# A change to a kernel

A Trainium2 kernel in raw Bass. Each change is traced through the code before it is run; then its result is given, and at the end why.

## The inputs

From the reference program:

~~~python
D_MODEL = 1024
BATCH = 1
SEQ = 1024
DEPTH = 1
DEC_BATCH = 8
DEC_SEQ = 4
PAST_LEN = 512
PAGE_SIZE = 128
NSA_HEADS = 8
NSA_KV_HEADS = 2
NSA_GROUP = NSA_HEADS // NSA_KV_HEADS
NSA_HEAD_DIM = 64
NSA_WIDTH = NSA_HEADS * NSA_HEAD_DIM
NSA_KV_WIDTH = NSA_KV_HEADS * NSA_HEAD_DIM
CMP_BLOCK = 32
CMP_STRIDE = 16
CMP_HIDDEN = 2 * NSA_HEAD_DIM
SEL_BLOCK = 64
SEL_TOPN = 16
WINDOW = 512
GLA_HEADS = 4
GLA_KEY_WIDTH = D_MODEL // 2
GLA_VAL_WIDTH = D_MODEL
GLA_DK = GLA_KEY_WIDTH // GLA_HEADS
GLA_DV = GLA_VAL_WIDTH // GLA_HEADS
GLA_GATE_RANK = 16
GLA_GATE_TAU = 16.0
GLA_CHUNK = 32
Q_BLOCK = 128
NORM_EPS = 1e-6
NEG_INF = -1e30
TINY = 1e-30
FORCE_BONUS = 1e4
IN_SIZES = (NSA_WIDTH, 6 * NSA_KV_WIDTH, 3 * NSA_HEADS, NSA_WIDTH, GLA_KEY_WIDTH, GLA_KEY_WIDTH, GLA_VAL_WIDTH, GLA_GATE_RANK, GLA_VAL_WIDTH, 2 * D_MODEL)
D_IN = NSA_WIDTH * 2 + 6 * NSA_KV_WIDTH + 3 * NSA_HEADS + 2 * GLA_KEY_WIDTH + 2 * GLA_VAL_WIDTH + GLA_GATE_RANK + 2 * D_MODEL
~~~

The reference program's inputs, by name, type and shape:

~~~text
x_prompt: float32 [1, 1024, 1024]
x_sample: float32 [8, 4, 1024]
cache_k_cmp: float32 [1, 40, 128, 2, 64]
cache_v_cmp: float32 [1, 40, 128, 2, 64]
cache_k_slc: float32 [1, 40, 128, 2, 64]
cache_v_slc: float32 [1, 40, 128, 2, 64]
cache_k_win: float32 [1, 8, 512, 2, 64]
cache_v_win: float32 [1, 8, 512, 2, 64]
state_gla: float32 [1, 8, 4, 128, 256]
page_table: int32 [8, 4]
norm_g: float32 [1, 1024]
w_in: float32 [1, 1024, 6952]
phi_k_pe: float32 [1, 32, 64]
phi_k_w1: float32 [1, 2048, 128]
phi_k_w2: float32 [1, 128, 64]
phi_v_pe: float32 [1, 32, 64]
phi_v_w1: float32 [1, 2048, 128]
phi_v_w2: float32 [1, 128, 64]
gla_alpha_up: float32 [1, 16, 512]
gla_alpha_b: float32 [1, 512]
gla_norm_g: float32 [1, 256]
w_branch_a: float32 [1, 512, 1024]
w_branch_b: float32 [1, 1024, 1024]
w_out: float32 [1, 1024, 1024]
final_norm_g: float32 [1024]
~~~

## The kernel

This version passes the check below. Parts that the changes do not touch are left out, as marked.

~~~python
from contextlib import ExitStack
import concourse.bass as bass
from concourse import mybir
F32 = mybir.dt.float32
FR = mybir.dt.float32r
I32 = mybir.dt.int32
ALU = mybir.AluOpType
ACT = mybir.ActivationFunctionType
AX = mybir.AxisListType.X
P = 128
D = 1024
KT = D // P
# ... lines 13 to 17 left out
TOK = SEQ + ST
# ... lines 19 to 36 left out
def hybrid_step(nc, a, outs):
# ... lines 38 to 47 left out
    def sem(name):
        if name not in sem_names:
            sem_names[name] = spare.pop() if spare else ctx.enter_context(
                nc.semaphore(name if stage == 0 else f"{name}_{stage}"))
        return sem_names[name]
# ... lines 53 to 68 left out
    with ctx:
        ps = ctx.enter_context(nc.psum_tensor("ps", [P, 8, 512], F32))
# ... lines 71 to 77 left out
        HH = 7232
# ... lines 79 to 126 left out
        def w_cols(src, c0, n=P):
            return [(slice(0, P), 0, n, src.rearrange("(k p) c -> p k c", p=P)[:, :, c0:c0 + n])]
        def w_pair(c0, r):
            return [(slice(0, P), HD * g, HD, vin[:, :, c0 + 256 * g + HD * r:c0 + 256 * g + HD * r + HD])
# ... lines 131 to 134 left out
        tiles = [Tile("key", j, w_cols(w_in, C_KV + P * c)) for j, c in enumerate((0, 1, 2, 4, 3, 5))]
        NKEY = len(tiles)
        tiles += [Tile("q", r, w_pair(C_Q, r)) for r in range(R)]
        tiles += [Tile("ga", 0, [(slice(0, P), 0, HD, vin[:, :, C_GATE:C_GATE + HD]),
                                 (slice(0, P), HD, RANK, vin[:, :, C_AL:C_AL + RANK])], m=HD + RANK)]
# ... lines 140 to 146 left out
        tiles += [Tile("mb", f, w_cols(w_in, C_MRG + D + P * f)) for f in range(KT)]
        spilled = {(t.kind, t.i): n for n, t in enumerate(tiles[FIRST:])}
# ... lines 149 to 160 left out
        class Ring:
# ... lines 162 to 195 left out
            def products_of(self, kind, c, n, bank, xH, xL, start, stop):
# ... lines 197 to 199 left out
                for k in range(t.kt):
                    mm = nc.tensor.matmul(ps[0:t.m, bank, 0:NF], w[:, c % 2, t.m * k:t.m * k + t.m], x[n][:, k, :],
                                          start=start and k == 0, stop=stop and k == t.kt - 1)
                return mm
            def products(self, c, n, bank, xH, xL, k0=0, k1=KT):
                t = self.tiles[c]
                for k in range(k0, min(k1, t.kt)):
                    for i, (w, x) in enumerate(((self.wH, xH), (self.wH, xL), (self.wL, xH))):
                        mm = nc.tensor.matmul(ps[0:t.m, bank, 0:NF], w[:, c % 2, t.m * k:t.m * k + t.m],
# ... lines 209 to 217 left out
        x_all = at("x_all", [P, TILES, D], REST + 51456)
# ... lines 219 to 221 left out
        junk1 = at("junk1", [P, D], REST + 92416)
        grow1 = at("grow1", [1, D], REST + 101152)
# ... lines 224 to 250 left out
        def bias_rows(dve, link, kv):
# ... lines 252 to 254 left out
            for s in range(16):
# ... lines 256 to 258 left out
                else:
                    ins = nc.vector.scalar_tensor_tensor(out=bsumw[:, :], in0=w1[:, s, :], scalar=col, in1=bsumw[:, :],
                                                         op0=ALU.mult, op1=ALU.add)
# ... lines 262 to 289 left out
        def tiles_by(u):
            c, n, t, bank = unit_of(u)
# ... lines 292 to 300 left out
        def pe_units(pe, count=1):
            for u in units("pe", count):
                c, n, t, bank = unit_of(u)
# ... lines 304 to 309 left out
                ring.products(c, n, bank, hH, hL).then_inc(sem("u_done"), 1)
        def act_units(act, count=1, weights=True):
            for u in units("act", count):
                c, n, t, bank = unit_of(u)
# ... lines 314 to 316 left out
                nc.scalar.activation(stg[:, u % NSTG, :], ps[:, bank, 0:NF], func,
# ... lines 318 to 320 left out
        def dve_units(dve, count=1, weights=True):
            for u in units("dve", count):
                c, n, t, bank = unit_of(u)
                if t.kind in ("za", "zb"):
                    dve.wait_ge(sem("f_act"), u + 1)
                    z, x = stg[:, u % NSTG, :], ps[:, bank, 0:NF]
# ... lines 327 to 334 left out
        def sp_units(sp, count=1):
            for u in units("sp", count):
                c, n, t, bank = unit_of(u)
# ... lines 338 to 344 left out
        nth_turned = {t: n for n, t in enumerate((0, 1, 2, 3, 4, 5, 6, 8, 7), 1)}
# ... lines 346 to 362 left out
                mm.then_inc(sem("xT_done"), 1)
# ... lines 364 to 388 left out
                pe.wait_ge(sem("h_high"), 3)
# ... lines 390 to 403 left out
                pe.wait_ge(sem("h_high"), 6)
# ... lines 405 to 447 left out
        def _(pool):
# ... lines 449 to 476 left out
            for v, name in enumerate(("phi_k_pe", "phi_v_pe")):
# ... lines 478 to 488 left out
        def _(dve):
# ... lines 490 to 503 left out
                dve.wait_ge(sem("h_high"), nth_turned[t])
# ... lines 505 to 529 left out
            for q in range(NPAGES):
                rr = slice(32 * q, 32 * q + 32)
# ... lines 532 to 534 left out
                link(nc.vector.tensor_tensor(idx[rr, :], idx[rr, :], pbase[rr, :].to_broadcast([32, DB]), ALU.add))
# ... lines 536 to 554 left out
        def _(act):
            def squares(i):
                for t in range(*norm_groups[i]):
# ... lines 558 to 561 left out
                    nc.scalar.activation(junk1[0:n, 0:D], x_all[0:n, t, :], ACT.Square,
                                         accum_out=ssq[0:n, t:t + 1]).then_inc(sem("squares"), 1)
            def root(i):
                t0, t1 = norm_groups[i]
                act.wait_ge(sem("squares"), t1)
                nc.scalar.activation(rstd[:, t0:t1], ssq[:, t0:t1], ACT.Sqrt, bias=eps_col, scale=1.0 / D)\
                    .then_inc(sem("sd_ready"), 1)
            def high_of_h(t):
                act.wait_ge(sem("xT_done"), nth_turned[t])
                for x, c, w, off in pieces(t):
                    ins = nc.scalar.activation(hH[x][:, :, c:c + w], xT_of(t)[:, :, off:off + w], ACT.Copy)
                ins.then_inc(sem("h_high"), 1)
# ... lines 574 to 604 left out
            for c in range(FIRST):
# ... lines 606 to 612 left out
                if t.kind == "ga":
# ... lines 614 to 616 left out
                    continue
# ... lines 618 to 632 left out
        def _(sp):
# ... lines 634 to 647 left out
            def store_tokens():
                for j, (pd, sd) in enumerate(((p_kc, s_kc), (p_vc, s_vc), (p_ks, s_ks), (p_kw, s_kw),
# ... lines 650 to 685 left out
        def _(pe):
# ... lines 687 to 698 left out
            def hidden(st):
# ... lines 700 to 707 left out
                for s in range(16):
                    wH, wL = w1H[s // 8][:, s % 8, :], w1L[:, s, :]
                    c0 = ROW * (4 * (s % 2) + s // 2 % 4) + s // 8
                    for i, (w, x) in enumerate(((wH, xH), (wH, xL), (wL, xH))):
# ... lines 712 to 776 left out
        def keys_of(copy, eng, par, kv):
            if kv == 1:
                eng.wait_ge(sem("hid_done"), 1)
            for g in range(G):
                for i, n in enumerate((ROW, ROW - 1)):
# ... lines 782 to 797 left out
        def _(dve):
# ... lines 799 to 822 left out
            def row_tables():
# ... lines 824 to 832 left out
                link(nc.vector.tensor_scalar(hi, hi, -1, 126, ALU.mult, ALU.add))
                link(nc.vector.tensor_scalar(si, hi, 23, None, ALU.logical_shift_left))
                link(nc.vector.tensor_copy(sl_row, zcol[:, 2:3]))
                link(nc.vector.tensor_scalar(zcb, zcb, t_row, sl_row, ALU.add, ALU.mult))
# ... lines 837 to 861 left out
            for g in range(G):
                rows = slice(HD * g, HD * g + HD)
# ... lines 864 to 879 left out
            for g in range(G):
                rows = slice(HD * g, HD * g + NCP)
                c = slice(HD * g, HD * g + HD)
# ... lines 883 to 886 left out
        def _(act):
# ... lines 888 to 903 left out
            def activations(st):
# ... lines 905 to 912 left out
                for src, c0, n in spans:
                    for i, func in enumerate((ACT.Identity, ACT.Sigmoid)):
# ... lines 915 to 1059 left out
        S = at("S", [P, 3, DV], 146112)
# ... lines 1061 to 1073 left out
        mixH = at("mixH", [P, KT, TOK], HH, FR)
        ta_at = [99008] + [140864 + 4 * TOK * f for f in range(4)] + [119872 + 4 * TOK * f for f in range(3)]
        ta = [at(f"ta{f}", [P, TOK], ta_at[f]) for f in range(KT)]
        mixL = [at(f"mixL{f}", [P, TOK], ta_at[f], FR) for f in range(KT)]
# ... lines 1078 to 1082 left out
        woH = [at("woH0", [P, KT, 512], 82112, FR), at("woH1", [P, KT, 512], 44096, FR)]
        woL = [at("woL0", [P, KT, 512], 157920, FR), at("woL1", [P, KT, 512], 60480, FR)]
        xr = at("xr", [P, 3, D], 174816)
        yy = at("yy", [P, 3, D], 187104)
        fg = at("fg", [P, D], 199392)
        jk = at("jk", [P, D], 203488)
        fst = small[:, 136:160]
        mixS = at("mixS", [P, KT, 3 * ST], HH + 33792, FR)
        ysum = at("ysum", [ST, D], 132672)
# ... lines 1092 to 1095 left out
        merges = [Tile("wa", f, [(slice(HD * g, HD * g + HD), 0, P, wba[g, :, :, P * f:P * f + P]) for g in range(G)], kt=R)
# ... lines 1097 to 1106 left out
        pairs = [(6, 7), (0, 1), (2, 3), (4, 5)]
# ... lines 1108 to 1129 left out
        def wo_high(act, j):
            act.wait_ge(wo_sem(j), 16 if j in (5, 6) else 16 * min(j + 1, 6))
            nc.scalar.activation(woH[j // 4][:, :, P * (j % 4):P * (j % 4) + P],
                                 wo_raw(j).rearrange("p (k c) -> p k c", c=P), ACT.Copy).then_inc(sem("wo_high"), 1)
        def wo_low(dve, j):
            dve.wait_ge(sem("wo_high"), j + 1)
            c = slice(P * (j % 4), P * (j % 4) + P)
            nc.vector.tensor_tensor(woL[j // 4][:, :, c], wo_raw(j).rearrange("p (k c) -> p k c", c=P),
                                    woH[j // 4][:, :, c].bitcast(F32), ALU.subtract).then_inc(sem("wo_low"), 1)
# ... lines 1139 to 1175 left out
        def diagonal_products(h, t):
            i, bank, c0 = h % 2, t // 4, P * (t % 4)
            past = (qi[i][:, P * t + CH:P * t + P], Q1[i][:, t, :], Q2[i][:, t, :])
            for x in range(4):
                rows = slice(CH * x, CH * x + CH)
                here = slice(P * t + CH * x, P * t + CH * x + CH)
                if x < 3:
                    nc.tensor.matmul(ps[rows, bank, c0 + CH * (x + 1):c0 + P], ki[i][:, here], past[x],
                                     start=True, stop=True)
            for x in range(4):
                rows = slice(CH * x, CH * x + CH)
                here = slice(P * t + CH * x, P * t + CH * x + CH)
                mm = nc.tensor.matmul(ps[rows, bank, c0 + CH * x:c0 + CH * x + CH], ki[i][:, here], qd[i][:, here],
# ... lines 1189 to 1202 left out
        def turn_v(pe, h, p):
            bank, j = value_bank(h, p), turned_tile(h, p)
# ... lines 1205 to 1214 left out
            for f in range(2):
                if j < 4:
                    for t in range(2 * j, 2 * j + 2):
                        c0 = DV * (t % 2) + P * f
                        mm = nc.tensor.transpose(ps[:, bank, c0:c0 + P], gv_of(h)[:, f, P * t:P * t + P], ident[:, :])
                else:
                    for x in range(4):
                        mm = nc.tensor.matmul(ps[32 * x:32 * x + ST, bank, P * f:P * f + P], gv_of(h)[:, f, SEQ:TOK],
# ... lines 1223 to 1234 left out
        def sums(dve, h):
# ... lines 1236 to 1238 left out
            nc.vector.tensor_tensor_scan(bsum_of(h), resets[min(h, 2)][:, :], zl_of(h)[:, :], 0.0, ALU.mult, ALU.add)\
# ... lines 1240 to 1310 left out
        def turned(act, h, p):
            bank, j = value_bank(h, p), turned_tile(h, p)
# ... lines 1313 to 1315 left out
            if j < 4:
                ins = nc.scalar.activation(vh[h % 2][:, 2 * j:2 * j + 2, :],
                                           ps[:, bank, :].rearrange("p (t c) -> p t c", t=2), ACT.Copy)
            else:
                ins = nc.scalar.activation(vh[h % 2][:, PT, :], ps[:, bank, 0:DV], ACT.Copy)
# ... lines 1321 to 1335 left out
        def load_qk(sp, h):
# ... lines 1337 to 1339 left out
            for j, kind in enumerate(("gq", "gk")):
# ... lines 1341 to 1401 left out
        def _(pe):
# ... lines 1403 to 1437 left out
            def scores(m):
# ... lines 1439 to 1445 left out
                bank = 4 if upper(m) else 0
                for n, c, w, f in cuts[m]:
                    r, i, br = U[n]
                    k0 = first_key(n) + c
                    for g in range(G):
                        rows = slice(HD * g, HD * g + HD)
                        mm = nc.tensor.matmul(ps[:, bank + g, P * f:P * (f + w)], qT[rows, r, P * i:P * i + P],
# ... lines 1453 to 1498 left out
            def z_scores(u):
# ... lines 1500 to 1502 left out
                for b in range(NB):
                    rows = slice(32 * b, 32 * b + 32)
# ... lines 1505 to 1517 left out
            def z_values(u):
                gp, br = ZU[u]
                pe.wait_ge(sem("zPT_copied"), u + 1)
                if br == 2:
                    for b in range(NB):
                        rows = slice(32 * b, 32 * b + 32)
                        mm = nc.tensor.matmul(ps[rows, 3, 0:P], zPTc[0:NCS, gp, rows], vcs[:, NB * gp + b, :],
                                              start=True, stop=True)
                else:
                    n = PU.index(ZU[u])
                    pe.wait_ge(sem(f"vp_loaded{n % 2}"), 16 * NB * (n // 2 + 1))
                    for j in range(5):
                        for b in range(NB):
                            rows = slice(32 * b, 32 * b + 32)
# ... lines 1532 to 1616 left out
        def _(pool):
# ... lines 1618 to 1642 left out
            new = slice(PAST, NK)
            def first_biases():
# ... lines 1645 to 1649 left out
                link(nc.gpsimd.tensor_scalar(zx[:, :], zx[:, :], t_row, None, ALU.add))
                link(nc.gpsimd.tensor_scalar(zb[:, 0, :], zx[:, :], sl_row, None, ALU.mult))
                link(nc.gpsimd.tensor_scalar(zt_new[:, :], zx[:, new], 0.0, BIG, ALU.is_lt, ALU.mult))
                link(nc.gpsimd.tensor_tensor(zb[:, 0, new], zb[:, 0, new], zt_new[:, :], ALU.add))
                for gp in range(2):
                    link(nc.gpsimd.tensor_scalar(zt_new[:, :], bcols, float(-NB * gp), b_row, ALU.add, ALU.is_equal))
                    link(nc.gpsimd.tensor_scalar(zt_new[:, :], zt_new[:, :], -BIG, BIG, ALU.mult, ALU.add))
                    link(nc.gpsimd.tensor_tensor(znew[:, gp, :], zb[:, 0, new], zt_new[:, :], ALU.add))
                link(nc.gpsimd.tensor_scalar(zb[:, 1, :], zx[:, :], float(WIN), BIG, ALU.is_ge, ALU.mult))
                link(nc.gpsimd.tensor_tensor(zb[:, 1, :], zb[:, 1, :], zb[:, 0, :], ALU.add))
# ... lines 1660 to 1697 left out
        def _(dve):
# ... lines 1699 to 1702 left out
            def cmp_score(i):
# ... lines 1704 to 1708 left out
                nc.vector.tensor_tensor(t, ps[:, i % 2, :], cdist[:, i % 2, :], ALU.add).then_inc(sem("cmp_scored"), 1)
# ... lines 1710 to 1716 left out
            def cmp_weights(i):
# ... lines 1718 to 1725 left out
                link(nc.vector.tensor_reduce(l, v8(e), AX, ALU.add))
# ... lines 1727 to 1744 left out
            def score(m):
                for p in range(parts_to[m - 1] if m else 0, parts_to[m]):
# ... lines 1747 to 1759 left out
                    for g in range(G):
# ... lines 1761 to 1763 left out
                        nc.vector.tensor_tensor_reduce(
                            sP[:, g, P * (spot[n] + c):P * (spot[n] + c + w)], ps[:, 4 * upper(m) + g, P * f:P * (f + w)],
                            dist[:, b0:b0 + P * w], slope_of(r, g), 3e38 if c == 0 else low, ALU.add, ALU.min, low)\
# ... lines 1767 to 1784 left out
            def drain(j):
# ... lines 1786 to 1790 left out
                nc.vector.tensor_tensor(o, o, ps[:, 6 + j % 2, :], ALU.add).then_inc(sem("o_added"), 1)
            def decode_queries(r):
                dve.wait_ge(sem("Qb_zero"), 1)
                for g in range(G):
                    rows = slice(HD * g, HD * g + HD)
# ... lines 1796 to 1799 left out
            def z_score(u):
# ... lines 1801 to 1805 left out
                if br == 2:
                    nc.vector.tensor_tensor_reduce(zSc[:, gp, :], ps[:, 3, 0:NCS], zcb, 1.0, 3e38, ALU.add, ALU.min, low)\
# ... lines 1808 to 1810 left out
                link(nc.vector.tensor_tensor_reduce(zS[:, 0:PAST], ps[:, 3, :], zb[:, br, 0:PAST], 1.0, 3e38, ALU.add,
                                                    ALU.min, low))
                nc.vector.tensor_tensor_reduce(zS[:, PAST:NK], zN[:, 2 * gp + br, :], znew[:, gp, :], 1.0, low, ALU.add,
# ... lines 1814 to 1831 left out
            def output(u):
# ... lines 1833 to 1843 left out
                link(nc.vector.scalar_tensor_tensor(out=orow[:, gp, :], in0=ps[:, 3, 0:HD], scalar=w0,
                                                    in1=orow[:, gp, :], op0=ALU.mult, op1=ALU.add))
                nc.vector.scalar_tensor_tensor(out=orow[:, gp, :], in0=ps[:, 3, HD:P], scalar=w1,
                                               in1=orow[:, gp, :], op0=ALU.mult, op1=ALU.add)\
# ... lines 1848 to 1862 left out
            def head_part(t):
# ... lines 1864 to 1877 left out
                elif t == 15:
                    tail_sums(link, 0)
                    link(nc.vector.tensor_reduce(bmt4[:, :, :], own, AX, ALU.add))
                    link(nc.vector.tensor_reduce(bmt[:, :], bmt4[:, :, :], AX, ALU.add))
# ... lines 1882 to 2119 left out
        def _(pe):
            def core(h):
# ... lines 2122 to 2197 left out
                pe.wait_ge(sem("S0_loaded"), 16 * (h + 1))
                pe.wait_ge(sem("go_copied"), ncore * h + PT - 1)
                for q in range(2):
                    for x in range(4):
                        b = 4 * q + x
                        nc.tensor.matmul(ps[32 * x:32 * x + DS, 6, DV * q:DV * q + DV],
                                         qd[i][:, SEQ + DS * b:SEQ + DS * b + DS], state_of(h)[:, b, :],
                                         start=(q == 0), stop=False)
                pe.wait_ge(sem("sA_ready"), h + 1)
                pe.wait_ge(sem("go_copied"), ncore * h + PT)
                for q in range(2):
                    for x in range(4):
                        rows = slice(32 * x, 32 * x + ST)
                        mm = nc.tensor.matmul(ps[:, (3, 4, 5, 7)[x], DV * q:DV * q + DV], Km[rows, q, :], vh[i][rows, PT, :],
                                              start=True, stop=True)
                mm.then_inc(sem("su_done"), 1)
                for q in range(2):
                    for x in range(4):
                        b = 4 * q + x
                        mm = nc.tensor.matmul(ps[32 * x:32 * x + DS, 6, DV * q:DV * q + DV], ATs[:, DS * b:DS * b + DS],
                                              vh[i][0:ST, PT, :], start=False, stop=(q == 1))
                mm.then_inc(sem("go_done"), 1)
            for h in range(GH):
                core(h)
            def turn(p):
                f, j = divmod(p, 3)
                pe.wait_ge(sem("og_normed"), PT * (f // 2) + min(4 * j + 4, PT))
                if j == 2:
                    pe.wait_ge(sem("sample_normed"), f // 2 + 1)
                if p >= 2:
                    pe.wait_ge(sem("og_cut"), p - 1)
                for t in range(4 * j, min(4 * j + 4, TILES)):
                    n = rows_of(t)
                    mm = nc.tensor.transpose(ps[:, 6 + p % 2, P * (t % 4):P * (t % 4) + n],
                                             og[0:n, t, P * f:P * f + P], ident[0:n, 0:n])
                mm.then_inc(sem("ogT_done"), 1)
            def tile(c):
                t = merges[c]
                pe.wait_ge(sem("m_w_low"), c + 1)
                if c >= 2:
                    pe.wait_ge(sem("f_out"), c - 1)
                xH, xL = (thirds(x) for x in ((oH, oL) if t.kind == "wa" else (ogH, ogL)))
                pieces = [3 * f + j for f in turns[c] for j in range(3)] if t.kind == "wa" else []
                for n in range(3):
                    if c == 0 and n == 0:
                        mring.products(0, 0, 0, xH, xL, 0, R - 2)
                        for r in (R - 2, R - 1):
                            pe.wait_ge(sem("o_low"), r + 1)
                            mring.products(0, 0, 0, xH, xL, r, r + 1)
                        continue
                    if c == KT and n == 0:
                        pe.wait_ge(sem("og_low"), KT - 1)
                        mring.products(c, 0, 3 * (c % 2), xH, xL, 0, KT - 1)
                        pe.wait_ge(sem("og_low"), KT)
                        mring.products(c, 0, 3 * (c % 2), xH, xL, KT - 1, KT)
                        continue
                    mm = mring.products(c, n, 3 * (c % 2) + n, xH, xL)
                    if n == 2:
                        mm.then_inc(sem("m_f_done"), 1)
                    for p in pieces[len(pieces) * n // 3:len(pieces) * (n + 1) // 3]:
                        turn(p)
            pe.wait_ge(sem("o_low"), R - 2)
            tile(0)
            pe.wait_ge(sem("go_copied"), ncore * GH)
            pe.wait_ge(sem("sS_ready"), DB * GH)
            for c in range(1, 2 * KT):
                tile(c)
            def out_products(t, half, bank, ks):
                n = rows_of(t)
                for k in ks:
                    tok = slice(P * t, P * t + n)
                    for i, (m, w) in enumerate(((mixH[:, k, tok], woH), (mixH[:, k, tok], woL), (mixL[k][:, tok], woH))):
# ... lines 2270 to 2275 stand in the diff
                        mm = nc.tensor.matmul(ps[0:2 * ST, bank, :], mixS[:, k, ST * i:ST * i + 2 * ST], w[half][:, k, :],
                                              start=(k == 0 and i == 0), stop=(k == KT - 1 and i == 1))
                return mm
            pe.wait_ge(sem("wo_low"), 4)
            pe.wait_ge(sem("mix_low"), KT - 1)
            for t in range(4):
                if t >= 1:
                    pe.wait_ge(sem("f_out"), 2 * KT - 1 + (t == 3))
                out_products(t, 0, pairs[t][0], range(KT - 1))
            pe.wait_ge(sem("mix_low"), KT)
            for t in range(4):
                out_products(t, 0, pairs[t][0], [KT - 1])
            pe.wait_ge(sem("f_out"), 2 * KT)
            pe.wait_ge(sem("wo_low"), KT)
            for t in range(4):
                out_products(t, 1, pairs[t][1], range(KT)).then_inc(sem("y_done"), 1)
            for n, t in enumerate(order):
                if n < 4:
                    continue
                pe.wait_ge(sem("y_added"), n - 3)
                if t == PT:
                    pe.wait_ge(sem("mixS_ready"), KT + 2)
                    for half in range(2):
                        mm = sample_products(half, pairs[n % 4][half])
                    mm.then_inc(sem("y_done"), 1)
                    continue
# ... lines 2302 to 2307 stand in the diff
            def gated(r):
                pool.wait_ge(sem(f"oF_loaded{r}"), 32)
                nc.gpsimd.tensor_tensor(oF[:, r, 0:SEQ], oF[:, r, 0:SEQ], zaF[:, r, 0:SEQ], ALU.mult)\
                    .then_inc(sem("o_gated"), 1)
            def normed(h):
                pool.wait_ge(sem("g_rstd"), 1 if h + 1 < GH else 2)
                for t in range(PT):
                    nc.gpsimd.tensor_scalar(ogv[:, t, h, :], ogv[:, t, h, :], grv[:, t, h:h + 1], None, ALU.mult)\
                        .then_inc(sem("og_normed"), 1)
            pool.wait_ge(sem("S_ready"), PT * (GH - 1))
            pool.dma_start(p_gla[0, 0, GH - 2], S[:, PT % 3, :]).then_inc(sem("pgla_moved"), 16)
            for r in range(R):
                gated(r)
            pool.wait_ge(sem("o_low"), R)
            for h in range(GH):
                normed(h)
            pool.wait_ge(sem("ogT_done"), 3 * KT)
            nc.gpsimd.memset(mixS[:, :, 2 * ST:3 * ST].bitcast(F32), 0.0).then_inc(sem("mixS_ready"), 1)
            for f in range(KT):
                pool.wait_ge(sem("mix_low"), f + 1)
                nc.gpsimd.tensor_copy(mixS[:, f, 0:ST], mixL[f][:, SEQ:TOK].bitcast(F32)).then_inc(sem("mixS_ready"), 1)
        @block.vector
        def _(dve):
            link = linker(dve, "dve_link")
            def masked(h, j):
                dve.wait_ge(sem("at_done"), 2 * h + j + 1)
                if h == 0 and j == 0:
                    dve.wait_ge(sem("av_done"), ncut)
                tt(AT[:, 512 * j:512 * j + 512].rearrange("p (t i) -> p t i", t=4),
                   ps[:, j, :].rearrange("p (t i) -> p t i", t=4),
                   tri[:, :].unsqueeze(1).to_broadcast([P, 4, P]), ALU.mult).then_inc(sem("at_copied"), 1)
            def state(h, t):
                c = PT * h + t
                dve.wait_ge(sem("upd_done"), c + 1)
                dst, u = S[:, (t + 1) % 3, :], ps[:, (4, 5, 2, 3)[t % 4], 0:DV]
                if h == 0 and t == 0:
                    dve.wait_ge(sem("o_spilled"), 16 * (R - 1))
                if t >= 1:
                    dve.wait_ge(sem("go_done"), ncore * h + t - 1)
                    dve.wait_ge(sem("S_ready"), c)
                    if t == 1 and h >= 1:
                        dve.wait_ge(sem("pgla_stored"), 16 * min(h, GH - 2))
                        if h + 1 == GH:
                            dve.wait_ge(sem("pgla_moved"), 16)
                    ins = nc.vector.scalar_tensor_tensor(out=dst, in0=S[:, t % 3, :], scalar=decs[h % 2][:, t, 10:11],
                                                         in1=u, op0=ALU.mult, op1=ALU.add)
                else:
                    ins = nc.vector.tensor_copy(dst, u)
                ins.then_inc(sem("S_ready"), 1)
            def sample(h):
                dve.wait_ge(sem("sA_done"), h + 1)
                link(tt(Km[:, :, :], ps[:, 3, 0:P].unsqueeze(1).to_broadcast([P, 2, P]),
                        bmt[:, :].unsqueeze(2).to_broadcast([P, 2, P]), ALU.mult))
                tt(ATs[:, :], ps[0:ST, 3, 2 * P:2 * P + ST], tris[:, :], ALU.mult).then_inc(sem("sA_ready"), 1)
            def sample_states(h):
                dve.wait_ge(sem("su_done"), h + 1)
                for n in range(DB):
                    b = 4 * (n % 2) + n // 2
                    s = state_of(h)[:, b, :]
                    nc.vector.scalar_tensor_tensor(out=s, in0=s,
                                                   scalar=ebs_of(h)[:, DS * b + DS - 1:DS * b + DS],
                                                   in1=ps[:, (3, 4, 5, 7)[b % 4], DV * (b // 4):DV * (b // 4) + DV],
                                                   op0=ALU.mult, op1=ALU.add).then_inc(sem("sS_ready"), 1)
            def variance(i):
                part = norm_parts[i]
                link(nc.vector.tensor_scalar(part(grv), part(gsv), 1.0 / DV, EPS, ALU.mult, ALU.add))
                dve.sem_inc(sem("g_var"), 1)
            def inverse_sd(i):
                part = norm_parts[i]
                dve.wait_ge(sem("g_sd"), i + 1)
                nc.vector.reciprocal(part(grv), part(gsv)).then_inc(sem("g_rstd"), 1)
            def gate_samples(r):
# ... lines 2380 to 2458 left out
                    sums(dve, h + 2)
                sample_states(h)
            variance_after = [8 * GH + GH - 1, 8 * GH + GH]
            def cut(f):
                staged(dve, "zb", f)
                z = z_of("zb", f)
                for j in range(3):
                    w = min(512, TOK - 512 * j)
                    c = slice(512 * j, 512 * j + w)
                    dve.wait_ge(sem("ogT_done"), 3 * f + j + 1)
                    nc.vector.tensor_tensor(z[:, c], ps[:, 6 + (3 * f + j) % 2, 0:w], z[:, c], ALU.mult)\
                        .then_inc(sem("og_cut"), 1)
            def low_of_og(f):
                dve.wait_ge(sem("og_high"), f + 1)
                nc.vector.tensor_tensor(ogL[:, f, :], z_of("zb", f)[:, :], ogH[:, f, :].bitcast(F32),
                                        ALU.subtract).then_inc(sem("og_low"), 1)
            dve.wait_ge(sem("g_squares"), variance_after[0])
            variance(1)
            for c in range(KT):
                if c == 5:
                    dve.wait_ge(sem("sgla_stored"), 8 * DB * GH)
                for f in turns[c]:
                    cut(f)
                    low_of_og(f)
                staged(dve, "ma", c)
                dve.wait_ge(sem("m_f_done"), c + 1)
                nc.vector.tensor_tensor(split3(ta[c][:, :]), banks(c % 2), split3(z_of("ma", c)[:, :]), ALU.mult)\
                    .then_inc(sem("f_out"), 1)
                if c == 0:
                    inverse_sd(1)
                    dve.wait_ge(sem("g_squares"), variance_after[1])
                    variance(2)
                    inverse_sd(2)
                    dve.wait_ge(sem("og_moved"), 16 * DB * GH)
                    dve.wait_ge(sem("pgla_stored"), 16 * (GH - 1))
                mring.low(dve, c + 2)
            for f in range(KT):
                c = KT + f
                x = z_of("mb", f)[:, :]
                staged(dve, "mb", f)
                dve.wait_ge(sem("m_f_done"), c + 1)
                nc.vector.tensor_tensor(split3(x), banks(c % 2), split3(x), ALU.mult).then_inc(sem("f_out"), 1)
                dve.wait_ge(sem("f_out"), c + 1)
                nc.vector.tensor_tensor(x, x, ta[f][:, :], ALU.add).then_inc(sem("mixed"), 1)
                if f + 2 < KT:
                    mring.low(dve, c + 2)
                if f < 4:
                    wo_low(dve, f)
                dve.wait_ge(sem("mix_high"), f + 1)
                nc.vector.tensor_tensor(mixL[f][:, :], x, mixH[:, f, :].bitcast(F32), ALU.subtract)\
                    .then_inc(sem("mix_low"), 1)
            for j in range(4, KT):
                wo_low(dve, j)
            dve.wait_ge(sem("fg_loaded"), 16)
            def y_add(n):
                m, b = rows_of(order[n]), pairs[n % 4][0]
                dve.wait_ge(sem(f"xr_loaded{n % 3}"), 16 * (n // 3 + 1))
                if n >= 3:
                    dve.wait_ge(sem(f"y_stored{n % 3}"), 16 * (n // 3))
                y, x = yy[0:m, n % 3, :], xr[0:m, n % 3, :]
                if order[n] == PT:
                    dve.wait_ge(sem("y_moved"), 1)
                    link(nc.vector.tensor_tensor(y, ps[0:m, b:b + 2, :].rearrange("p a c -> p (a c)"), x, ALU.add))
                    nc.vector.tensor_tensor(y, y, ysum[:, :], ALU.add).then_inc(sem("y_added"), 1)
                    return
                if n < TILES - 1:
                    dve.wait_ge(sem("y_done"), n + 1)
                    nc.vector.tensor_tensor(y, ps[0:m, b:b + 2, :].rearrange("p a c -> p (a c)"), x, ALU.add)\
                        .then_inc(sem("y_added"), 1)
                    return
                dve.wait_ge(sem("y_half"), 1)
                nc.vector.tensor_tensor(y[:, 0:512], ps[:, b, :], x[:, 0:512], ALU.add).then_inc(sem("y_added"), 1)
# ... lines 2531 to 2538 stand in the diff
                if n < TILES - 1:
# ... lines 2540 to 2548 stand in the diff
                w = D if n < TILES - 1 else 512
                for c in range(0, D, w):
                    y = yy[0:m, n % 3, c:c + w]
                    nc.vector.scalar_tensor_tensor(out=y, in0=y, scalar=r, in1=fg[0:m, c:c + w], op0=ALU.mult,
                                                   op1=ALU.mult).then_inc(sem("y_ready"), 1)
            for n in range(TILES):
                y_add(n)
                y_finish(n)
        @block.scalar
        def _(act):
            squares = 0
            def square(h, t):
                nonlocal squares
                n = rows_of(t)
                if squares >= 1:
                    act.wait_ge(sem("g_squares"), squares)
                nc.scalar.activation(gjunk[0:n, :], og[0:n, t, DV * h:DV * h + DV], ACT.Square,
                                     accum_out=gss[0:n, GH * t + h:GH * t + h + 1]).then_inc(sem("g_squares"), 1)
                squares += 1
            def output(h, t):
                act.wait_ge(sem("go_done"), ncore * h + t + 1)
                nc.scalar.activation(og[:, t, DV * h:DV * h + DV], ps[:, 6 + t % 2, 0:DV], ACT.Copy)\
                    .then_inc(sem("go_copied"), 1)
                if h + 1 < GH:
                    act.wait_ge(sem("go_copied"), ncore * h + t + 1)
                    square(h, t)
            def sd(i):
                part = norm_parts[i]
                act.wait_ge(sem("g_var"), i + 1)
                nc.scalar.activation(part(gsv), part(grv), ACT.Sqrt).then_inc(sem("g_sd"), 1)
            def o_high(r):
                act.wait_ge(sem("o_gated"), r + 1)
                act.wait_ge(sem("oS_gated"), r + 1)
                nc.scalar.activation(oH[:, r, :], oF[:, r, :], ACT.Copy).then_inc(sem("o_high"), 1)
            def sample_output(h):
                act.wait_ge(sem("go_done"), ncore * (h + 1))
                if h == 0:
                    act.wait_ge(sem("o_spilled"), 16 * R)
                nc.scalar.activation(ogs[:, h % 2, :], ps[:, 6, :], ACT.Copy).then_inc(sem("go_copied"), 1)
            def sample_square(h):
                act.wait_ge(sem("og_moved"), 16 * DB * (h + 1))
                square(h, PT)
            for h in range(GH):
                next1, next2 = h + 1 < GH, h + 2 < GH
                if h == 0:
                    turned(act, 0, 0)
                    tail_keys(act, 0, 1)
                    for p in range(1, NV):
                        turned(act, 0, p)
                    exps(act, 1)
                    exp_below(act, 2)
                else:
                    if next1:
                        decays(act, h + 1)
                    tail_keys(act, h, 0)
                    tail_keys(act, h, 1)
                    if next1:
                        inverse_decays(act, h + 1)
                    if h == 1:
                        exp_below(act, 3)
                for t in range(PT):
                    output(h, t)
                    if next1 and t < NV:
                        turned(act, h + 1, t)
                    if next2 and t == 1 + h:
                        log_above(act, h + 2)
                    if not next1 and t == 1:
                        sd(0)
                    if not next1 and t >= 2:
                        if t < 4:
                            o_high(t - 2)
                        elif 5 <= t < 7:
                            o_high(t - 3)
                        elif t == 7:
                            mring.high(act, 0)
                            mring.high(act, 1)
                if h >= 1:
                    sample_square(h - 1)
                if h == 0:
                    last_gates_out(act)
                sample_output(h)
            act.wait_ge(sem("go_copied"), ncore * GH)
            for t in range(PT):
                square(GH - 1, t)
            sd(1)
            sample_square(GH - 1)
            sd(2)
            act.wait_ge(sem("g_rstd"), 3)
            for h in range(GH):
                nc.scalar.activation(ogv[0:ST, PT, h, :], ogv[0:ST, PT, h, :], ACT.Copy,
                                     scale=grv[0:ST, PT, h:h + 1]).then_inc(sem("sample_normed"), 1)
            for c in range(KT):
                for f in turns[c]:
                    act.wait_ge(sem("og_cut"), 3 * f + 3)
                    nc.scalar.activation(ogH[:, f, :], z_of("zb", f)[:, :], ACT.Copy).then_inc(sem("og_high"), 1)
                mring.high(act, c + 2)
            for f in range(KT):
                if f + 2 < KT:
                    mring.high(act, KT + f + 2)
                if f < 4:
                    if f == 0:
                        act.wait_ge(sem("m_f_done"), KT)
                    wo_high(act, f)
                if f == KT - 1:
                    act.wait_ge(sem("m_f_done"), 2 * KT)
                    wo_high(act, 4)
                act.wait_ge(sem("mixed"), f + 1)
                nc.scalar.activation(mixH[:, f, :], z_of("mb", f)[:, :], ACT.Copy).then_inc(sem("mix_high"), 1)
            act.wait_ge(sem("mix_high"), KT)
            act.wait_ge(sem("ogT_done"), 3 * KT)
            nc.scalar.activation(mixS[:, :, ST:2 * ST], mixH[:, :, SEQ:TOK].bitcast(F32), ACT.Copy)\
                .then_inc(sem("mixS_ready"), 1)
            for j in range(5, KT):
                wo_high(act, j)
            squared = 0
            def y_square(src, ss, added):
                nonlocal squared
                act.wait_ge(sem("y_added"), added)
                if squared:
                    act.wait_ge(sem("y_squared"), squared)
                w = src.shape[1]
                nc.scalar.activation(jk[0:src.shape[0], 0:w], src, ACT.Square, accum_out=ss).then_inc(sem("y_squared"), 1)
                squared += 1
            for n, t in enumerate(order):
                if t == PT:
                    b = pairs[n % 4][0]
                    act.wait_ge(sem("y_done"), n + 1)
                    act.wait_ge(sem("m_f_done"), 2 * KT)
                    nc.scalar.activation(ysum[:, :], ps[ST:2 * ST, b:b + 2, :].rearrange("p a c -> p (a c)"), ACT.Copy)\
                        .then_inc(sem("y_moved"), 1)
                m = rows_of(t)
                ss, r = fst[0:m, 2 * n:2 * n + 1], fst[0:m, 2 * n + 1:2 * n + 2]
                if n < TILES - 1:
# ... lines 2682 to 2688 stand in the diff
        def _(sp):
            def load_state(h):
                if 1 <= h < GH - 1:
                    sp.wait_ge(sem("sgla_stored"), 8 * DB * h)
                sp.dma_start(state_of(h)[:, :, :], a["state_gla"][0, :, h].rearrange("b k v -> k b v")).then_inc(sem("S0_loaded"), 16)
            load_state(0)
            for h in range(GH):
                if h + 2 < GH:
                    load_qk(sp, h + 2)
                    load_v(sp, h + 2)
                if h == 0:
                    sp.wait_ge(sem("orow_spilled"), 32)
                    for b in range(DB):
                        for g in range(G):
                            sp.dma_start(oN[DS * b:DS * b + DS, :].rearrange("t (r g d) -> t g r d", r=R, g=G)[:, g],
                                         orow_spill[b, R * g:R * g + R].rearrange("r t d -> t r d"))\
                                .then_inc(sem("oN_loaded"), 16)
                if h + 2 == GH:
                    sp.wait_ge(sem("raw_read"), GH)
                    for r in range(R):
                        sp.dma_start(zaF[:, r, :], spill_of("za", r)).then_inc(sem(f"oF_loaded{r}"), 16)
                        if r == 0:
                            sp.wait_ge(sem("elem_done"), GH)
                        sp.dma_start(oF[:, r, 0:SEQ], o_spill[:, r, :]).then_inc(sem(f"oF_loaded{r}"), 16)
                else:
                    sp.wait_ge(sem("S_ready"), PT * (h + 1))
                    sp.dma_start(p_gla[0, 0, h], S[:, PT % 3, :]).then_inc(sem("pgla_stored"), 16)
                if h + 1 == GH:
                    sp.wait_ge(sem("su_done"), GH)
                    mring.load(sp, 2)
                    sp.wait_ge(sem("go_done"), ncore * GH)
                    load_item(sp, 1)
                    load_item(sp, 2)
                sp.wait_ge(sem("go_copied"), ncore * (h + 1))
                for b in range(DB):
                    sp.dma_start(og[DS * b:DS * b + DS, PT, DV * h:DV * h + DV],
                                 ogs[32 * (b % 4):32 * (b % 4) + DS, h % 2, DV * (b // 4):DV * (b // 4) + DV])\
                        .then_inc(sem("og_moved"), 16)
                if h + 2 == GH:
                    sp.wait_ge(sem("su_done"), h + 1)
                    load_state(h + 1)
                    mring.load(sp, 0)
                for b in range(DB // 2):
                    sp.wait_ge(sem("sS_ready"), DB * h + 2 * b + 2)
                    sp.dma_start(s_gla[0, b:DB:4, h].rearrange("b k v -> k b v"),
                                 state_of(h)[:, b:DB:4, :])\
                        .then_inc(sem("sgla_stored"), 16)
                if h + 2 < GH:
                    load_state(h + 1)
                if h + 2 == GH:
                    mring.load(sp, 1)
                    load_item(sp, 0)
            loads = 3
            def load_to(c):
                nonlocal loads
                while loads < c:
                    mring.load(sp, loads)
                    loads += 1
            for i in range(3, len(items)):
                kind, f = items[i]
                if kind != "mb" and items[i - 1][0] == "ma":
                    load_to(items[i - 1][1] + 3)
                load_item(sp, i)
                if kind == "ma":
                    load_to(f + 3)
                elif kind == "mb":
                    if f == 0:
                        sp.wait_ge(sem("og_low"), KT)
                    if f < 5:
                        if f >= 1:
                            sp.wait_ge(sem("wo_low"), f)
# ... lines 2760 to 2774 left out
            sp.dma_start(fg[:, :], a["final_norm_g"].unsqueeze(0).to_broadcast([P, D])).then_inc(sem("fg_loaded"), 16)
            for n, t in enumerate(order):
                if n + 3 < TILES:
                    sp.wait_ge(sem("y_added"), n + 1)
# ... lines 2779 to 2781 left out
                w = D if n < TILES - 1 else 512
                for c in range(0, D, w):
                    if c:
                        sp.wait_ge(sem("y_ready"), n + 2)
                    sp.dma_start(dst[:, c:c + w], yy[0:rows_of(t), n % 3, c:c + w]).then_inc(sem(f"y_stored{n % 3}"), 16)
            for s, count in enumerate((3, 3, 4)):
# ... lines 2788 to 2797 left out
_OUTS = ([(1, SEQ, D), (DB, DS, D)] + [(1, 1, SEQ, G, HD)] * 4 + [(1, 1, WIN, G, HD)] * 2 + [(1, 1, GH, DK, DV)]
         + [(1, DB, DS, G, HD)] * 4 + [(1, DB, WIN, G, HD)] * 2 + [(1, DB, GH, DK, DV)])
def kernel(**inputs):
# ... lines 2801 to 2810 left out
    outs = [nc.dram_tensor(f"out_{i}", shape, F32, kind="ExternalOutput").ap() for i, shape in enumerate(_OUTS)]
# ... lines 2812 to 2814 left out
~~~

## The check

Each version is built for the chip and then run in the instruction-level simulator with its race detector on. The run must end, and the outputs must be finite and agree with the reference within bounds. A version can fail by a data race, a semaphore race, a deadlock, NaN or inf, wrong values, a read of memory that it has not written, or a refusal by the build. The simulator fills memory that was never written with NaN and refuses most reads of bytes that still belong to an earlier tile.

## Change 1, to the kernel above

~~~diff
--- before.py
+++ after.py
@@ -2270,6 +2270,17 @@
                         mm = nc.tensor.matmul(ps[0:n, bank, :], m, w[half][:, k, :],
                                               start=(k == 0 and i == 0), stop=(k == KT - 1 and i == 2))
                 return mm
+            def last_products(n, t):
+                tok = slice(P * t, P * t + P)
+                for c in (0, 256):
+                    bank = pairs[(n + c // 256) % 4][1]
+                    if c:
+                        pe.wait_ge(sem("y_added"), n - 2)
+                    for k in range(KT):
+                        for i, (m, w) in enumerate(((mixH[:, k, tok], woH), (mixH[:, k, tok], woL), (mixL[k][:, tok], woH))):
+                            mm = nc.tensor.matmul(ps[:, bank, c:c + 256], m, w[1][:, k, c:c + 256],
+                                                  start=(k == 0 and i == 0), stop=(k == KT - 1 and i == 2))
+                    mm.then_inc(sem("y_done"), 1)
             def sample_products(half, bank):
                 for k in range(KT):
                     for i, w in enumerate((woH, woL)):
@@ -2302,6 +2313,8 @@
                 mm = out_products(t, 0, pairs[n % 4][0], range(KT))
                 if n == TILES - 1:
                     mm.then_inc(sem("y_half"), 1)
+                    last_products(n, t)
+                    continue
                 out_products(t, 1, pairs[n % 4][1], range(KT)).then_inc(sem("y_done"), 1)
         @block.gpsimd
         def _(pool):
@@ -2531,8 +2544,14 @@
                 dve.wait_ge(sem("y_squared"), n + 1)
                 nc.vector.tensor_scalar(fst[:, 20:21], fst[:, 19:20], 1.0 / D, EPS, ALU.mult, ALU.add)\
                     .then_inc(sem("half_var"), 1)
-                dve.wait_ge(sem("y_done"), n + 1)
-                nc.vector.tensor_tensor(y[:, 512:D], ps[:, b + 1, :], x[:, 512:D], ALU.add).then_inc(sem("y_added"), 1)
+                for j, c in enumerate((512, 768)):
+                    dve.wait_ge(sem("y_done"), n + 1 + j)
+                    nc.vector.tensor_tensor(y[:, c:c + 256], ps[:, pairs[(n + j) % 4][1], c - 512:c - 256], x[:, c:c + 256], ALU.add)\
+                        .then_inc(sem("y_added"), 1)
+                    if j == 0:
+                        dve.wait_ge(sem("y_squared"), n + 2)
+                        nc.vector.scalar_tensor_tensor(out=fst[:, 21:22], in0=fst[:, 22:23], scalar=1.0 / D, in1=fst[:, 20:21],
+                                                       op0=ALU.mult, op1=ALU.add).then_inc(sem("half_var"), 1)
             def y_finish(n):
                 m = rows_of(order[n])
                 ss, r = fst[0:m, 2 * n:2 * n + 1], fst[0:m, 2 * n + 1:2 * n + 2]
@@ -2540,9 +2559,9 @@
                     dve.wait_ge(sem("y_squared"), n + 1)
                     nc.vector.tensor_scalar(r, ss, 1.0 / D, EPS, ALU.mult, ALU.add).then_inc(sem("y_var"), 1)
                 else:
-                    dve.wait_ge(sem("y_squared"), n + 2)
-                    dve.wait_ge(sem("half_var"), 1)
-                    nc.vector.scalar_tensor_tensor(out=r, in0=ss, scalar=1.0 / D, in1=fst[:, 20:21], op0=ALU.mult,
+                    dve.wait_ge(sem("y_squared"), n + 3)
+                    dve.wait_ge(sem("half_var"), 2)
+                    nc.vector.scalar_tensor_tensor(out=r, in0=ss, scalar=1.0 / D, in1=fst[:, 21:22], op0=ALU.mult,
                                                    op1=ALU.add).then_inc(sem("y_var"), 1)
                 dve.wait_ge(sem("y_sd"), n + 1)
                 link(nc.vector.reciprocal(r, ss))
@@ -2682,7 +2701,8 @@
                     y_square(yy[0:m, n % 3, :], ss, n + 1)
                 else:
                     y_square(yy[:, n % 3, 0:512], fst[:, 19:20], n + 1)
-                    y_square(yy[:, n % 3, 512:D], ss, n + 2)
+                    y_square(yy[:, n % 3, 512:768], fst[:, 22:23], n + 2)
+                    y_square(yy[:, n % 3, 768:D], ss, n + 3)
                 act.wait_ge(sem("y_var"), n + 1)
                 nc.scalar.activation(ss, r, ACT.Sqrt).then_inc(sem("y_sd"), 1)
         @block.sync
~~~

### Trace

1. Hunks in order.
 - PE, `last_products(n, t)`: new matmuls on `woH[1]`/`woL[1]` in two 256-column pieces. PSUM bank is `pairs[(n + c // 256) % 4][1]`; it waits on `y_added` before the second piece and increments `y_done` once per piece.
 - PE loop: for `n == TILES - 1`, `last_products` replaces the single `out_products(t, 1, ...)`.
 - DVE `y_add`: the 512-column add becomes two 256-column adds, each incrementing `y_added`. After the first, a `scalar_tensor_tensor` writes `fst[:, 21:22]` from columns 22 and 20 and increments `half_var`.
 - DVE `y_finish`: the last tile waits for `y_squared` n+3 and `half_var` 2, and reads `fst[:, 21:22]`.
 - ACT: the second square becomes two, into `fst[:, 22:23]` and `ss`.

2. Constants. D = 1024 and P = 128. SEQ gives PT = 8 prompt tiles, and the sample tile makes TILES = 9. The last position is n = 8, `pairs[0] = (6, 7)`, `pairs[1] = (0, 1)`. The last tile is a prompt tile: the PT branch on PE ends in `continue` before `y_half`, which the last DVE tile awaits. So `tok` is 128 wide and the full-partition `ps[:, bank, ...]` fits.

3. PE banks at n = 8. The first half goes to bank 6 and increments `y_half`. With c = 0, bank is `pairs[8 % 4][1]` = 7, columns 0:256. With c = 256, bank is `pairs[9 % 4][1]` = 1, columns 256:512. Is bank 7 free? Its last user was n = 4. The loop head `pe.wait_ge(sem("y_added"), n - 3)` asks for 5, met by the add for n = 4. Closed.

4. Is bank 1 free? Its last user was n = 5. `pe.wait_ge(sem("y_added"), n - 2)` asks for 6. Positions 0 to 7 add one each, so 6 is the add for n = 5. If position 5 were the sample tile, ACT also reads its banks into `ysum`, but DVE waits for `y_moved` before the adds that lead to `y_added`. No later position up to 8 uses bank 1 otherwise: n = 6 has (2,3), n = 7 has (4,5). Closed in either case.

5. PSUM conflicts while the pieces run. The Trainium skill's PSUM page says that two engines on one bank and quadrant collide even at disjoint columns, so splitting within one bank would be unsafe. While PE fills bank 7, DVE reads bank 6 after `y_half`. When DVE reads bank 7 after `y_done` 9, PE writes bank 1. DVE reads bank 1 after `y_done` 10, when PE has no more matmuls in the printed loop. The two pieces sit in different banks, so nothing collides. Is the accumulation sound? Each bank has one group, `start` on k = 0, i = 0, and `stop` on k = 7, i = 2. No other open group shares bank 7 or 1, so clearing bits over the whole bank hurts nothing.

6. Operands. `w` is the list `woH` or `woL`; `w[1][:, k, c:c + 256]` is [128, 256] of FR, a subset of the moving operand used before. The stationary slice is the same as in `out_products`. Output is 256 fp32 = 1 KiB within a bank. High and low halves were ready: PE waited `wo_low` KT and `mix_low` KT earlier in its program. Closed.

7. `y_done` counts. Positions 0 to 3 give 4, 4 to 7 give 8, and n = 8 gives 9 and 10. DVE waits `n + 1 + j`: 9, then 10. Matmuls complete in program order, by the skill's tensor page, so each count names its piece.

8. DVE columns. j = 0: c = 512, bank 7, PSUM columns 0:256, y and x columns 512:768. j = 1: c = 768, bank `pairs[1][1]` = 1, PSUM columns 256:512, y and x columns 768:1024. PE wrote exactly those columns: weights 0:256 into bank 7 and 256:512 into bank 1. The values match.

9. `y_added` and `y_squared` by hand. After n = 7 both stand at 8. DVE adds y[0:512]: `y_added` 9. ACT waits 9, squares into column 19: `y_squared` 9. DVE waits 9, writes column 20, `half_var` 1. DVE j = 0: `y_added` 10. ACT waits n + 2 = 10, and its own `squared` = 9, and writes column 22: `y_squared` 10. DVE waits n + 2 = 10, writes column 21, `half_var` 2. DVE j = 1: `y_added` 11. ACT waits 11 and writes `ss`: `y_squared` 11. `y_finish` waits 11 and `half_var` 2. No wait asks for an unreachable value.

10. Can it hang? PE's wait for 6 needs DVE through n = 5, whose `y_done` values were issued before. DVE's wait for `y_squared` 10 inside `y_add` needs only ACT after `y_added` 10, already issued. ACT's wait for 11 comes after. The chain alternates DVE, ACT, DVE without a cycle. SP's `y_added` waits reach n + 1 = 6 at most, because of `n + 3 < TILES`, so the extra increments alter no meaning there.

11. Is the DVE read of `fst[:, 20:21]` ordered after its write? No wait on `half_var` 1 stands before the new `scalar_tensor_tensor`, while the old code had one. The Vector page warns that the pipeline flush alone does not protect a same-engine read of a just-written [P,1] statistic. Here, though, the writer is followed on DVE by the `tensor_tensor` of y[512:768], whose completion gives `y_added` 10; ACT waits for 10 and gives `y_squared` 10; the reader waits for 10. The queue is strict FIFO, and that page says one intervening DVE op removes the stale read. The order rests on the completion of a later DVE instruction covering an earlier one. The kernel relies on the same kind of fact on ACT, where `high_of_h` increments only on its last piece. The path holds, with some doubt left on how the detector credits it on DVE.

12. Other small buffers. Column 21 is read after `half_var` 2, which only DVE increments, in order. Column 22 is within `fst = small[:, 136:160]`, 24 columns; the pairs 2n, 2n+1 end at 17, and 19 to 22 are distinct. Whether left-out code uses `small[:, 158]` under another name does not show; `fst` spans it. Each column is written before it is read: 19 and 22 by `accum_out`, 20 and 21 by DVE.

13. `jk` is rewritten by ACT with width 256; each square waits for the previous `y_squared`. The y columns squared at each step are those whose `y_added` was awaited. The scaling of y in two 512 halves follows `y_squared` 11, reached after all three adds and squares. `y_ready` and the stores are unchanged.

14. Arithmetic. Column 20 = s19/D + EPS; column 21 = s22/D + column 20; r = ss/D + column 21. That is the mean square over 512 + 256 + 256 columns plus EPS, added once.

15. Weighing. The riskiest new accesses are the write of bank 1, closed by `pe.wait_ge(sem("y_added"), n - 2)`, and the read of column 20, closed through `dve.wait_ge(sem("y_squared"), n + 2)`. No certain fault was found; the remaining possibility is a race report on column 20. The forecast is a pass.

Verdict before the run: it passes the check (chance of passing: 87 in 100).

### Result

The version passed the check. It also gave the right result on a Trainium2 chip.

## Why change 1 passed

A near version failed with a data race:

~~~text
PsumBankConflict: PSUM bank conflict (core 0): DVE READ(ps) and the earlier PE WRITE(ps) both use PSUM bank 7, partitions 0-31, and nothing orders them: the earlier instruction is PE instruction #7886 and engine DVE is only synchronized with PE instructions through #7867.
Prior Instruction I-14128 :  PE Matmult out=[dt.float32@ps_set+3840:[[4096, 128], [1, 256]]] in=[dt.float32r@woH1_3341_set+3328:[[4096, 128], [1, 256]], dt.float32r@mixH_3316_set+7232:[[8448, 128], [1, 128]]] start_tensor_calc=False stop_tensor_calc=False tile_size=(128, 128) tile_position=(0, 0) 
[cut]
~~~

From that version to this one:

~~~diff
--- before.py
+++ after.py
@@ -2271,7 +2271,10 @@
                                               start=(k == 0 and i == 0), stop=(k == KT - 1 and i == 2))
                 return mm
-            def last_products(t, bank):
+            def last_products(n, t):
                 tok = slice(P * t, P * t + P)
                 for c in (0, 256):
+                    bank = pairs[(n + c // 256) % 4][1]
+                    if c:
+                        pe.wait_ge(sem("y_added"), n - 2)
                     for k in range(KT):
                         for i, (m, w) in enumerate(((mixH[:, k, tok], woH), (mixH[:, k, tok], woL), (mixL[k][:, tok], woH))):
@@ -2311,5 +2314,5 @@
                 if n == TILES - 1:
                     mm.then_inc(sem("y_half"), 1)
-                    last_products(t, pairs[n % 4][1])
+                    last_products(n, t)
                     continue
                 out_products(t, 1, pairs[n % 4][1], range(KT)).then_inc(sem("y_done"), 1)
@@ -2544,5 +2547,5 @@
                 for j, c in enumerate((512, 768)):
                     dve.wait_ge(sem("y_done"), n + 1 + j)
-                    nc.vector.tensor_tensor(y[:, c:c + 256], ps[:, b + 1, c - 512:c - 256], x[:, c:c + 256], ALU.add)\
+                    nc.vector.tensor_tensor(y[:, c:c + 256], ps[:, pairs[(n + j) % 4][1], c - 512:c - 256], x[:, c:c + 256], ALU.add)\
                         .then_inc(sem("y_added"), 1)
                     if j == 0:
~~~

The riskiest place is the last tile's second half, now produced in two 256-column pieces. DVE adds the first piece as soon as `y_done` reaches 9, while PE goes on with the second.

`bank = pairs[(n + c // 256) % 4][1]` keeps them apart. At n = 8 the first piece uses bank 7 and the second uses `pairs[1][1]` = 1. DVE reads with the matching `pairs[(n + j) % 4][1]`. Bank 1 was last used at n = 5, and `pe.wait_ge(sem("y_added"), n - 2)` waits for 6, the add of position 5, before PE overwrites it.

The near version passed `pairs[n % 4][1]`, bank 7, for both pieces, and DVE read `b + 1` = 7. Its message names a DVE read and a PE write in bank 7, with the write at columns 256 to 511 (offset 3840 = 7·512 + 256). DVE was ordered with PE only through an earlier instruction. Disjoint columns do not help: the PSUM page states that two engines on one bank and quadrant at once collide even so, and the message applies the same bank rule. That the DVE instruction was the first 256-column add is likely; the part of the message shown does not name it.

The trace in hindsight. The forecast was right. Steps 3, 4, 5 and 8 decided it: banks 7 and 1, the wait for 6, and matching columns. The recounts of `y_done` (9, 10), `y_added` (9, 10, 11), `y_squared` (9, 10, 11) and `half_var` (1, 2) hold.

Step 2 says "The last tile is a prompt tile: the PT branch on PE ends in `continue` before `y_half`"; this infers from the code, since `order` is left out. Its reason is wrong: for a sample tile `y_add` returns before it reaches the `y_half` wait. The conclusion holds because `y_finish` for the last position waits on `half_var`, which, in the printed code, only the branch of `y_add` after that return increments.

Step 11 left open whether column 20 is ordered before its read without a `half_var` 1 wait. The pass settles that the detector accepts it; for the chip, the Vector page's remark that one intervening DVE op removes the stale read, and the ACT round trip, support it.

To carry over. When a PSUM result is split so that one engine drains the first piece while PE computes the next, check that the pieces lie in different banks (or at least in different quadrants), and that PE waits for the last reader of any extra bank.
